# A change to a kernel

A Trainium2 kernel in raw Bass for eight cores. Each change is traced through the code before it is run; then its result is given, and at the end why.

## The inputs

From the reference program:

~~~python
D_MODEL = 1024
BATCH = 1
SEQ = 512
DEPTH = 1
CTX_LEN = 256
GRID_W = 64
A_HEADS = 8
A_DH = 64
A_DV = 2 * A_DH
A_WIDTH = A_HEADS * A_DV
H_HEADS = 8
H_DK = 128
H_DV = 128
H_WIDTH = H_HEADS * H_DV
CHUNK = 64
Q_BLOCK = 128
ROPE_BASE = 10000.0
EPS = 1e-6
IN_COLS = (
    ("attn_k", A_HEADS * 2 * A_DH),
    ("attn_v", A_WIDTH),
    ("hgrn_i", H_WIDTH),
    ("hgrn_f_fwd", H_HEADS * H_DK),
    ("hgrn_f_bwd", H_HEADS * H_DK),
    ("attn_q", A_HEADS * 2 * A_DH),
    ("hgrn_q", H_HEADS * H_DK),
    ("attn_z", A_WIDTH),
    ("hgrn_z", H_WIDTH),
    ("merge_gate", 2 * D_MODEL),
)
IN_WIDTH = (4 * A_HEADS * A_DH + A_WIDTH + H_WIDTH + 3 * H_HEADS * H_DK
            + A_WIDTH + H_WIDTH + 2 * D_MODEL)
kernel_name = "hybrid_diffattn_hgrn2_dit_layer"
_drawn_inputs = setup_inputs
def setup_inputs(seed: int = 0) -> dict:
    key = jax.random.key(seed)
    ks = jax.random.split(key, 24)
    D = D_MODEL
    def nrm(k, shape, s):
        return jax.random.normal(k, shape, jnp.float32) * s
    return {
        "x": nrm(ks[0], (BATCH, SEQ, D), 1.0),
        "c": nrm(ks[1], (BATCH, D), 1.0),
        "ctx": nrm(ks[2], (BATCH, CTX_LEN, D), 1.0),
        "c_ctx": nrm(ks[3], (D,), 1.0),
        "w_mod": nrm(ks[4], (DEPTH, D, 3 * D), D ** -0.5),
        "b_mod": nrm(ks[5], (DEPTH, 3 * D), 0.02),
        "norm_gain": 1.0 + nrm(ks[6], (DEPTH, D), 0.02),
        "w_in": nrm(ks[7], (DEPTH, D, IN_WIDTH), D ** -0.5),
        "q_norm_gain": 1.0 + nrm(ks[8], (DEPTH, A_DH), 0.02),
        "k_norm_gain": 1.0 + nrm(ks[9], (DEPTH, A_DH), 0.02),
        "lambda_q1": nrm(ks[10], (DEPTH, A_DH), 0.1),
        "lambda_k1": nrm(ks[11], (DEPTH, A_DH), 0.1),
        "lambda_q2": nrm(ks[12], (DEPTH, A_DH), 0.1),
        "lambda_k2": nrm(ks[13], (DEPTH, A_DH), 0.1),
        "subln_gain": 1.0 + nrm(ks[14], (DEPTH, A_DV), 0.02),
        "hgrn_lb_fwd": nrm(ks[15], (DEPTH + 1, H_HEADS * H_DK), 0.5),
        "hgrn_lb_bwd": nrm(ks[16], (DEPTH + 1, H_HEADS * H_DK), 0.5),
        "hgrn_norm_gain": 1.0 + nrm(ks[17], (DEPTH, H_DV), 0.02),
        "w_br_attn": nrm(ks[18], (DEPTH, A_WIDTH, D), A_WIDTH ** -0.5),
        "w_br_hgrn": nrm(ks[19], (DEPTH, H_WIDTH, D), H_WIDTH ** -0.5),
        "w_out": nrm(ks[20], (DEPTH, D, D), D ** -0.5),
    }
def setup_inputs(seed=0):
    import zlib
    import numpy as np
    out = dict(_drawn_inputs(seed))
    spreads = {}
    factors = {'b_mod': 3.099,
     'norm_gain': 7.153,
     'q_norm_gain': 8.0,
     'k_norm_gain': 8.0,
     'lambda_q1': 8.0,
     'lambda_q2': 4.428,
     'subln_gain': 8.0,
     'hgrn_lb_fwd': 8.0,
     'hgrn_lb_bwd': 8.0,
     'hgrn_norm_gain': 8.0}
    for name, (base, spread) in spreads.items():
        noise = np.random.default_rng([zlib.crc32(name.encode()), seed]).standard_normal(out[name].shape)
        drawn = base * np.exp(spread * noise) if base else spread * noise
        out[name] = jnp.asarray(drawn.astype(out[name].dtype))
    for name, factor in factors.items():
        out[name] = (out[name] * factor).astype(out[name].dtype)
    return out
~~~

## The kernel

This version passes the check below. Parts that the changes do not touch are left out, as marked.

~~~python
from contextlib import ExitStack
import concourse.bass as bass
from concourse import mybir
F32 = mybir.dt.float32
F32R = mybir.dt.float32r
I32 = mybir.dt.int32
ALU = mybir.AluOpType
ACT = mybir.ActivationFunctionType
AX = mybir.AxisListType
CORES = 8
P = 128
D = 1024
# ... lines 13 to 15 left out
T = TL + TC
# ... lines 17 to 20 left out
HEADS = 8
DH = 64
HO = HEADS * TOK
LEVELS = 6
UC = 256
RING = 3
SLOTS = 3
# ... lines 28 to 31 left out
COL = {"k": 0, "v": 1024, "i": 2048, "f": 3072, "b": 4096, "q": 5120, "hq": 6144, "zA": 7168, "zH": 8192,
       "gA": 9216, "gH": 10240}
SMALL = {}
_at = 0
for _n, _w in (("cc", 2 * KB), ("bm", 3 * KB), ("ng", KB), ("lb", 4 * HEADS), ("parts", 2), ("ident", P),
               ("gH", 1), ("gA", 1), ("gq", 1), ("gk", DH), ("sel", TOK), ("cosl", 4 * DH), ("sinl", 4 * DH),
               ("coso", TOK), ("sino", TOK), ("pairs", P), ("rot", P), ("mf", NEAR), ("mb", NEAR)):
    SMALL[_n] = slice(_at, _at + _w)
    _at += _w
SMALL_COLS = _at
SMALL_FIRST = SMALL["gH"].start
def units_of(*names):
    return [(m, u) for m in names for u in range(D // UC)]
MOD = [("mod", u) for i in range(D // UC) for u in (i, D // UC + i)]
TAIL = units_of("v", "wbh", "wba", "wo")
# ... lines 47 to 101 stand in the diff
SPLIT = [n for n, (m, u) in enumerate(UNITS) if m in ("fb", "k") or (m, u) in OWN]
FIRST_TAIL = SPLIT.index(UNITS.index(TAIL[0]))
BEGIN = len(MOD) + 1
RAW = []
for _n, _unit in enumerate(UNITS):
    _t = _n - (len(UNITS) - len(TAIL))
    if _n < BEGIN:
        RAW.append((0, 1, 2, RING, 0, 1, 2, RING, 0)[_n])
    elif _t >= 0 and _t % 4 == 3:
# ... lines 111 to 119 stand in the diff
    if m >= FIRST_TAIL:
        return m - FIRST_TAIL in (2, 6, 8, 13)
    return False
LOWER = {True: [m for m in range(len(SPLIT)) if lower_on_pool(m)],
         False: [m for m in range(len(SPLIT)) if not lower_on_pool(m)]}
class Chain:
    def __init__(self, eng, sem):
        self.eng, self.sem, self.n = eng, sem, 0
    def __call__(self, ins):
        self.n += 1
        ins.then_inc(self.sem, 1)
        self.eng.wait_ge(self.sem, self.n)
def hybrid_layer(nc, a, out):
    with ExitStack() as ctx:
# ... lines 134 to 136 left out
        def place(name, shape, dt=F32, offset=None):
# ... lines 138 to 140 left out
            if offset is None:
# ... lines 142 to 148 left out
        qbd = place("qbd", [P, HEADS, P])
        hq = place("hq", [P, HO])
# ... lines 151 to 153 left out
        zg = {"zH": place("zH_out", [P, HO]), "zA": place("zA_out", [P, HO]), "gH": hq,
              "gA": small[:, SMALL["pairs"].start:SMALL["pairs"].start + HO]}
# ... lines 156 to 158 left out
        lbd = place("lbd", [P, 2, HEADS])
        om = place("om", [P, 2, HEADS])
# ... lines 161 to 167 left out
        nmax = place("nmax", [P, HEADS])
        esum = place("esum", [P, HEADS])
        coef = place("coef", [P, HEADS])
# ... lines 171 to 185 left out
        wsplit = [place(f"wsplit{i}", [P, 2, KB, UC], F32R) for i in range(SLOTS)]
# ... lines 187 to 223 left out
        KT = top[0]
        xt = place("xt", [P, TILES, D])
        qsq, qroot, qu, qcos, qsin, qr = (place(n, [P, HO], offset=KT + 2048 * i) for i, n in enumerate(
# ... lines 227 to 230 left out
        kT = place("kT", [P, HEADS, T], offset=KT)
        sumA = [place(f"sumA{k}", [P, HEADS, 2, TOK], F32R, offset=o) for k, o in enumerate(
# ... lines 233 to 252 left out
        sig_c, sc_ready, mod_final = sem("sig_c"), sem("sc_ready"), sem("mod_final")
# ... lines 254 to 259 left out
        silu_ready, kp_ready = sem("silu_ready"), sem("kp_ready")
# ... lines 261 to 279 left out
        def unit_source(n):
            what, u = UNITS[n]
            if what == "fb":
                m, c0, w = a["w_fb"], u * UC, UC
            elif what == "mod":
# ... lines 285 to 296 left out
        def index(*unit):
            return UNITS.index(unit)
        def split_index(*unit):
            return SPLIT.index(index(*unit))
        def split_buffer(m):
            return wsplit[SLOT[m]] if m < FIRST_TAIL else wtail[(m - FIRST_TAIL) % len(wtail)]
        def lo_wait(eng, m):
            pool = lower_on_pool(m)
            eng.wait_ge(lo_pool if pool else lo_dve, LOWER[pool].index(m) + 1)
        def split_wait(eng, m):
            what, u = UNITS[SPLIT[m]]
            if what == "k":
                eng.wait_ge(kblk_ready, 3 * u + 3)
            elif what == "fb":
                eng.wait_ge(b_ready, u + 1)
            else:
                eng.wait_ge(prod_ready, OWN.index((what, u)) + 1)
        def own_wait(eng, what):
            eng.wait_ge(joined, OWN.index((what, 3)) + 1)
        block = ctx.enter_context(nc.Block())
        @block.sync
        def _(sp):
# ... lines 319 to 323 left out
            for n in range(len(UNITS)):
# ... lines 325 to 327 left out
                if before is not None:
                    if before in SPLIT:
                        lo_wait(sp, SPLIT.index(before))
                    elif before in PLAIN:
                        sp.wait_ge(plain_used, PLAIN.index(before) + 1)
                    else:
                        sp.wait_ge(gacc_ready, UNITS[before][1] + 1)
                if RAW[n] >= RING and n >= len(MOD):
# ... lines 336 to 338 left out
                if UNITS[n] == MOD[-1]:
# ... lines 340 to 342 left out
                if UNITS[n] == ("v", 0):
                    sp.wait_ge(hk_ready, 2 * TILES)
                    sp.dma_start(xo[:], a["x_own"]).then_inc(xo_in, 16)
            for i, ks in enumerate((slice(0, 6), slice(6, KB))):
# ... lines 347 to 352 left out
        def _(pe):
# ... lines 354 to 358 left out
            def product(what, u, both):
                o = OWN.index((what, u))
                m = split_index(what, u)
                if (what, u) == ("hq", 0):
                    pe.wait_ge(own_ready, 1)
                lo_wait(pe, m)
                if o >= 2:
                    pe.wait_ge(prod_copied, o - 1)
                dst = ps[3 + o % 2][:, 0:UC]
                for k in range(KB):
                    mm(dst, both(k), split_buffer(m)[:, 0, k, :], start=(k == 0), stop=False)
                    last = mm(dst, both(k), split_buffer(m)[:, 1, k, :], start=False, stop=(k == KB - 1))
                last.then_inc(prod_ready, 1)
            def mod_product(u):
                o = OWN.index(("mod", u))
                m = split_index("mod", u)
                lo_wait(pe, m)
                if o >= 2:
                    pe.wait_ge(prod_copied, o - 1)
                dst = ps[3 + o % 2][0:4, 0:UC]
                for k in range(KB):
                    cond = ccs[:, k, :, :].rearrange("p a c -> p (a c)")
                    mm(dst, cond, split_buffer(m)[:, 0, k, :], start=(k == 0), stop=False)
                    last = mm(dst, cond, split_buffer(m)[:, 1, k, :], start=False, stop=(k == KB - 1))
                last.then_inc(prod_ready, 1)
            def mod_join(u):
# ... lines 385 to 390 stand in the diff
                              c["parts"][0:4, :], start=True, stop=True)
                last.then_inc(joined, 1)
            def join(what, u):
                o = OWN.index((what, u))
                pe.wait_ge(prod_copied, o + 1)
                if what == "v":
                    for cb in range(2):
                        j = 2 * u + cb
                        for part in range(2):
                            last = mm(ps[6][:, j * TOK:(j + 1) * TOK],
                                      prod_v[:, o % 2, (2 * cb + part) * P:(2 * cb + part + 1) * P], c["sel"],
                                      start=(part == 0), stop=(part == 1))
                    last.then_inc(joined, 1)
                    return
                if (what, u) == ("hq", 0):
                    pe.wait_ge(mod_final, 4)
                    pe.wait_ge(tables_in, 16)
                elif u == 0:
                    pe.wait_ge(own_free, FINISHED.index(what))
# ... lines 410 to 417 left out
            def scan_values(u):
                n = index("i", u)
                raw_wait(pe, n)
                if u == 0:
                    pe.wait_ge(own_free, FINISHED.index("i"))
# ... lines 423 to 428 left out
            def attention_values(u):
                o = OWN.index(("v", u))
                m = split_index("v", u)
# ... lines 432 to 441 left out
            def gate_f_block(h, k):
                def toks(part):
                    return hT[:, k, part, :].rearrange("p (a b) -> p a b", b=TC)[:, 0::2, :]
                w = split_buffer(split_index("fb", h))
                return mm3(ps[0].rearrange("p (a b) -> p a b", b=TC), w[:, 0, k, 0:P], w[:, 1, k, 0:P],
                           toks(0), toks(1), k == 0, k == KB - 1)
            def gate_b_block(h, k, bank, t):
                w = split_buffer(split_index("fb", h))
                return mm3(PS[:, bank, 0:t.stop - t.start], w[:, 0, k, P:UC], w[:, 1, k, P:UC],
                           hT[:, k, 0, t], hT[:, k, 1, t], k == 0, k == KB - 1)
            def gate_f_logits(h):
                lo_wait(pe, split_index("fb", h))
# ... lines 454 to 463 left out
            def first_gates(k):
                if k == 0:
                    lo_wait(pe, split_index("fb", 0))
                h_wait(pe, k)
                last = gate_f_block(0, k)
                if k == KB - 1:
                    last.then_inc(f_ready, 1)
                gate_b_block(0, k, 1, slice(0, TL))
                last = gate_b_block(0, k, 2, slice(TL, T))
                if k == KB - 1:
                    last.then_inc(b_ready, 1)
# ... lines 475 to 487 left out
                    last = mm(dst, kb[:, s, b_at[t]], qdec[:, s, 1, :], start=t not in f_at, stop=True)
                last.then_inc(at_ready, 1)
            def x_transposes(t):
                pe.wait_ge(diag_ready, t // 2 + 1)
                if t >= 2:
                    pe.wait_ge(xT_copied, t - 1)
                b = 5 * (t % 2)
                for k in range(KB):
                    last = mm(two(b)[:, k * P:(k + 1) * P], xt[:, t, k * P:(k + 1) * P], rms_diag[:, t, :],
                              start=True, stop=True)
                last.then_inc(xT_ready, 1)
            x_transposes(0)
# ... lines 500 to 528 stand in the diff
            def key_block(i):
                j, bk = divmod(i, 3)
                m = split_index("k", j)
                if bk == 0:
                    lo_wait(pe, m)
                if i >= 3:
                    pe.wait_ge(kblk_copied, i - 2)
                elif i == 0:
                    pe.wait_ge(f_copied, HEADS)
                    pe.wait_ge(b_copied, HEADS)
                w = split_buffer(m)
                for t in range(2):
                    tok = slice((2 * bk + t) * P, (2 * bk + t + 1) * P)
# ... lines 542 to 545 left out
            def key_transposes(i):
# ... lines 547 to 549 left out
                else:
                    pe.wait_ge(at_copied, HEADS)
# ... lines 552 to 556 left out
            def intra(st):
# ... lines 558 to 562 left out
                for h in range(HEADS):
# ... lines 564 to 566 left out
            for what, *at in STEPS:
# ... lines 568 to 573 left out
                elif what == "own":
                    product(*at, own_h)
                elif what == "join":
                    join(*at)
# ... lines 578 to 581 left out
                elif what == "kT":
# ... lines 583 to 585 left out
                elif what == "qss":
                    pe.wait_ge(mod_final, 4)
                    pe.wait_ge(own_free, FINISHED.index("q") + 1)
# ... lines 589 to 614 left out
            def scores(h):
# ... lines 616 to 618 left out
                mm(ps[b], qbd[:, h, :], kT[:, h, 0:512], start=True, stop=True)
                mm(ps[b + 1][:, 0:T - 512], qbd[:, h, :], kT[:, h, 512:T], start=True, stop=True).then_inc(s_ready, 1)
# ... lines 621 to 633 left out
            for d in range(KB):
                if d > 0:
                    scores(d)
                if d == 6:
                    pe.wait_ge(own_free, FINISHED.index("gv"))
# ... lines 639 to 650 left out
            def keep_clock(n):
                for _ in range(n):
# ... lines 653 to 656 left out
            weights_T(HEADS - 1)
            scan_values(1)
            pe.wait_ge(wTh_ready, HEADS)
            pe.wait_ge(wTl_ready, HEADS)
# ... lines 661 to 666 left out
            for u in range(4):
                attention_values(u)
                if u > 0:
                    join("v", u - 1)
            join("v", 3)
            pe.wait_ge(yl_ready, 1)
            for u in range(4):
                product("wbh", u, lambda k: yHL[:, k, :, :].rearrange("p a t -> p (a t)"))
                if u == 0:
                    norm_sums(1)
                else:
                    join("wbh", u - 1)
            join("wbh", 3)
            for what, src, n in (("wba", yAL, 2), ("wo", mHL, 3)):
# ... lines 681 to 683 left out
                for u in range(4):
                    product(what, u, lambda k: src[:, k, :, :].rearrange("p a t -> p (a t)"))
                    if u > 0:
                        join(what, u - 1)
                join(what, 3)
        @block.scalar
        def _(act):
            link = Chain(act, act_chain)
            f = nc.scalar.activation
            def split_hi(m):
                n = SPLIT[m]
                raw_wait(act, n)
                j = m - FIRST_TAIL
                if j == 1:
                    act.wait_ge(plain_used, len(PLAIN))
                elif 0 <= j < len(wtail):
                    act.wait_ge(sum_ready, KB + {0: 3, 2: 6}.get(j, KB))
                elif m >= FIRST_TAIL:
                    split_wait(act, m - len(wtail))
# ... lines 703 to 712 stand in the diff
                act.wait_ge(prod_ready, o + 1)
                if o >= 2:
                    act.wait_ge(joined, o - 1)
                if what == "v":
                    dst, src = prod_v[:, o % 2, :], ps[3 + o % 2]
                else:
                    dst, src = prod[rows, o % 2, :], ps[3 + o % 2][rows, 0:UC]
                f(dst, src, ACT.Copy).then_inc(prod_copied, 1)
            act.wait_ge(small_in, 16)
            f(modT[:, 0:KB, :], cc, ACT.Sigmoid).then_inc(sig_c, 1)
            def squares(i):
                act.wait_ge(x_in[i], 16)
                for t in (2 * i, 2 * i + 1):
                    link(f(sqx[:], xt[:, t, :], ACT.Square, accum_out=ssx[:, t:t + 1]))
                act.sem_inc(ssx_ready, 1)
            def xT_copy(t):
                act.wait_ge(xT_ready, t + 1)
                f(xnT[:, :, 0, t * P:(t + 1) * P], two(5 * (t % 2)).rearrange("p (k t) -> p k t", k=KB),
                  ACT.Copy).then_inc(xT_last, 1)
            def modulate(k):
                act.wait_ge(mod_final, k // 2 + 1)
                act.wait_ge(xT_copied, 4)
                act.wait_ge(xT_last, 2)
                if k >= 4:
                    h_wait(act, k - 4)
                src = xnT[:, k, 0, :]
                f(htmp[:, k % 4, 0:TL], src[:, 0:TL], ACT.Identity, scale=modT[:, KB + k, 0:1], bias=modT[:, k, 0:1])
                f(htmp[:, k % 4, TL:T], src[:, TL:T], ACT.Identity, scale=modT[:, KB + k, 1:2],
                  bias=modT[:, k, 1:2]).then_inc(h_ready, 1)
            def mod_hi(o):
                split_hi(split_index(*MOD[o]))
# ... lines 744 to 778 stand in the diff
                s = h % 2
                if h >= 2:
                    act.wait_ge(at_ready, h - 1)
                act.wait_ge(f_ready, h + 1)
                f(gate_k[:, 0, h * TOK:(h + 1) * TOK], ps[0][:, 0:TOK], ACT.Sigmoid, scale=-1.0)
                f(kf[:, s, :], ps[0][:, TOK:512], ACT.Sigmoid, scale=-1.0).then_inc(f_copied, 1)
            def gate_copy_b(h):
                s = h % 2
                act.wait_ge(b_ready, h + 1)
                f(gate_k[:, 1, h * TOK:(h + 1) * TOK], two(1)[:, 0:TOK], ACT.Sigmoid, scale=-1.0)
                f(kb[:, s, :], two(1)[:, TOK:T], ACT.Sigmoid, scale=-1.0).then_inc(b_copied, 1)
            def at_copy(h):
                act.wait_ge(at_ready, h + 1)
# ... lines 792 to 795 left out
            def finish(what):
                own_wait(act, what)
                if what == "q":
                    f(qr[:], ps[7], ACT.Copy)
                    f(qsq[:], ps[7], ACT.Square).then_inc(own_free, 1)
                elif what in ("gA", "gH"):
                    f(zg[what][:], ps[7], ACT.Sigmoid).then_inc(own_free, 1)
                else:
                    if what != "hq":
                        act.wait_ge(silu_ready, ("hq", "zH", "zA").index(what))
                    f(silu_in[:], ps[7], ACT.Copy)
                    link(f((hq if what == "hq" else zg[what])[:], ps[7], ACT.Sigmoid))
                    act.sem_inc(zsig_ready, 1)
                    act.sem_inc(own_free, 1)
            def halves(ap, l, which):
                return ap.rearrange("p (n two b) -> p n two b", two=2, b=1 << l)[:, :, which, :]
            def mix(st):
                act.wait_ge(levels_ready, st + 1)
                if st == 0:
                    act.wait_ge(silu_ready, 1)
                    f(mixQ[:], hq[:], ACT.Copy).then_inc(mix_ready, 1)
                    return
                l = st - 1
                act.wait_ge(mix_used, st)
                for dst, src, side in ((mixQ, gate_q, 0), (mixK, gate_k, 1)):
                    f(halves(dst[:], l, 1 - side), halves(src[:, 0, :], l, 1 - side), ACT.Copy)
                    last = f(halves(dst[:], l, side), halves(src[:, 1, :], l, side), ACT.Copy)
                last.then_inc(mix_ready, 1)
            def key_copy(i):
                act.wait_ge(kblk_ready, i + 1)
                if i >= 2:
                    act.wait_ge(u_ready, i - 1)
                elif i == 0:
                    act.wait_ge(at_ready, HEADS)
                f(raw2[:, i % 2, 0, :], ps[i % 3], ACT.Copy)
                f(raw2[:, i % 2, 1, :], ps[i % 3], ACT.Square).then_inc(kblk_copied, 1)
            def kT_copy(i):
                act.wait_ge(kT_ready, i + 1)
                if i == 0:
                    act.wait_ge(qbd_ready, 1)
                j, bk = divmod(i, 3)
                f(kT[:, 2 * j:2 * j + 2, bk * 2 * P:(bk + 1) * 2 * P],
                  ps[6].rearrange("p (h t) -> p h t", h=2), ACT.Copy).then_inc(kT_copied, 1)
            for what, *at in STEPS:
                if what == "f":
                    gate_copy_f(*at)
                    if at[0] == 1:
                        act.wait_ge(lam_ready, 1)
# ... lines 844 to 853 stand in the diff
                    at_copy(*at)
                elif what == "k":
# ... lines 856 to 863 stand in the diff
                    mix(at[0] + 1)
                elif what == "qss":
                    act.wait_ge(qss_ready, 1)
                    f(qroot[:], ps[5], ACT.Sqrt, scale=1.0 / DH, bias=epsv[:, 0:1]).then_inc(qroot_ready, 1)
            def hkh_copy(t):
                act.wait_ge(hk_ready, 2 * t + 1)
                f(hk[:, :, 0, t, :], two(2 * (2 * t % 3)).rearrange("p (k t) -> p k t", k=KB),
                  ACT.Copy).then_inc(hkh_copied, 1)
            for t in range(TILES):
                hkh_copy(t)
                if t in (2, 4):
                    kT_copy(9 + t // 2)
# ... lines 876 to 888 left out
            def sum_copy(n):
                act.wait_ge(sum_ready, n + 1)
                if n == KB:
                    act.wait_ge(s_ready, HEADS)
                if n < KB:
                    f(sumH[:, n, :], ps[n % 2], ACT.Copy).then_inc(sum_copied, 1)
                else:
                    f(sumA[n - KB][:, :, 0, :], ps[n % 2].rearrange("p (h t) -> p h t", h=HEADS),
# ... lines 897 to 906 left out
            wT_hi(HEADS - 1)
# ... lines 908 to 920 left out
            for d in range(KB):
                sum_copy(KB + d)
                if d == 2:
                    split_hi(FIRST_TAIL)
                elif d == 4:
                    branch_copy(0, 7)
                    split_hi(FIRST_TAIL + 1)
                elif d == 5:
                    branch_root(0)
                    split_hi(FIRST_TAIL + 2)
            copies = {3: ["v0"], 4: ["v1"], 5: ["v2"], 6: ["v3"], 8: ["wbh1", "wbh2"], 9: ["wbh3"], 10: ["wba0"],
                      11: ["wba1"], 13: ["wba2", "wba3"], 15: ["wo0", "wo1", "wo2", "wo3"]}
            for j in range(3, len(TAIL)):
                split_hi(FIRST_TAIL + j)
                if j == 3:
                    upper(yHL, yH, 1)
                elif j == 7:
                    branch_copy(1, 6)
                    prod_copy("wbh", 0)
# ... lines 940 to 942 left out
                for unit in copies.get(j, ()):
                    prod_copy(unit[:-1], int(unit[-1]))
                if j == 13:
                    upper(mHL, mT, 3)
        @block.vector
        def _(dve):
            link = Chain(dve, dve_chain)
            v = nc.vector
            def bc(ap, shape):
                return ap.to_broadcast(shape)
            def split_lo(m):
                n = SPLIT[m]
                dve.wait_ge(hi_ready, m + 1)
# ... lines 956 to 965 stand in the diff
            v.memset(lamv[:], 1.0)
            dve.wait_ge(small_in, 16)
            lbs = c["lb"].rearrange("p (d l h) -> p d l h", d=2, l=2)
            v.tensor_tensor(lbd[:], lbs[:, :, 1, :], lbs[:, :, 0, :], ALU.subtract).then_inc(lb_ready, 1)
            dve.wait_ge(sig_c, 1)
            link(v.tensor_tensor(cc, cc, modT[:, 0:KB, :], ALU.mult))
            link(v.tensor_copy(ccs[:, :, 0, :], cc))
            v.tensor_tensor(ccs[:, :, 1, :], cc, ccs[:, :, 0, :].bitcast(F32), ALU.subtract).then_inc(sc_ready, 1)
            def weighted(dst, w, k):
                if k == 0:
                    return v.tensor_scalar(dst, w, cc[:, 0, 0:1], None, ALU.mult)
                return v.scalar_tensor_tensor(dst, w, cc[:, k, 0:1], dst, ALU.mult, ALU.add)
            def mod_finish(i):
# ... lines 979 to 985 left out
                v.tensor_tensor(modT[:, sc, :], modT[:, sc, :], bc(c["ng"][:, sh].unsqueeze(2), [P, 2, 2]),
                                ALU.mult).then_inc(mod_final, 1)
            def h_parts(k):
                dve.wait_ge(h_ready, k + 1)
                v.tensor_copy(hT[:, k, 0, :], htmp[:, k % 4, :]).then_inc(h_hi, 1)
                dve.wait_ge(h_hi, k + 1)
                v.tensor_tensor(hT[:, k, 1, :], htmp[:, k % 4, :], hT[:, k, 0, :].bitcast(F32),
                                ALU.subtract).then_inc(h_lo, 1)
# ... lines 994 to 998 left out
            def xT_copy(t):
                dve.wait_ge(xT_ready, t + 1)
                v.tensor_copy(xnT[:, :, 0, t * P:(t + 1) * P], two(5 * (t % 2)).rearrange("p (k t) -> p k t", k=KB)
                              ).then_inc(xT_copied, 1)
            def mod_lo(o):
                split_lo(split_index(*MOD[o]))
            x_diag(0)
            mod_lo(0)
            xT_copy(0)
            xT_copy(1)
            x_diag(1)
            mod_lo(1)
            xT_copy(2)
# ... lines 1012 to 1037 stand in the diff
            cosl = c["cosl"].rearrange("p (t d) -> p t d", d=DH)
            sinl = c["sinl"].rearrange("p (t d) -> p t d", d=DH)
            g = c["gk"].unsqueeze(1)
            v.tensor_tensor(cosl, cosl, bc(g, [P, 4, DH]), ALU.mult)
            for lo, src in ((0, 16), (16, 0), (32, 48), (48, 32)):
                v.tensor_tensor(sinl[:, :, lo:lo + 16], sinl[:, :, lo:lo + 16], bc(g[:, :, src:src + 16], [P, 4, 16]),
                                ALU.mult)
            v.tensor_scalar(gqs[:], c["gq"], DH ** -0.5, None, ALU.mult)
            v.tensor_scalar(gAs[:], c["gA"], 1.0 - LAM_INIT, None, ALU.mult)
            dve.wait_ge(lam_in, 16)
            lam = lamq
            link(v.tensor_tensor(lam[:, 0:4:2, :], lam[:, 0:4:2, :], lam[:, 1:4:2, :], ALU.mult))
            v.tensor_reduce(lame[:], lam[:, 0:4:2, :], AX.X, ALU.add).then_inc(lam_ready, 1)
            def decays_f(h):
# ... lines 1052 to 1067 left out
            def decays_b(h):
                s, o = h % 2, slice(h * TOK, (h + 1) * TOK)
                dve.wait_ge(b_copied, h + 1)
                omb = om[:, 1, h:h + 1]
                K, F, C = kb[:, s, :], keep, cum
                v.tensor_scalar(gate_k[:, 1, o], gate_k[:, 1, o], omb, None, ALU.mult)
                v.scalar_tensor_tensor(K[:, 0:NEAR], K[:, 0:NEAR], omb, c["mb"], ALU.mult, ALU.mult)
                link(v.tensor_scalar(K[:, NEAR:], K[:, NEAR:], omb, None, ALU.mult))
                v.tensor_scalar(gate_f[:, 1, o], gate_k[:, 1, o], -1.0, 1.0, ALU.mult, ALU.add)
                link(v.tensor_scalar(F[:], K, -1.0, 1.0, ALU.mult, ALU.add))
                Ff, Fb = gate_f[:, 0, o], gate_f[:, 1, o][:, ::-1]
                v.tensor_tensor_scan(qcum[:, 0, :], Ff, Ff, 1.0, ALU.mult, ALU.min)
                v.tensor_tensor_scan(qcum[:, 1, ::-1], Fb, Fb, 1.0, ALU.mult, ALU.min)
                link(v.tensor_tensor_scan(C[:, 1:KB_N + 1], F[:], F[:], 1.0, ALU.mult, ALU.min))
                v.tensor_tensor(K, K, C[:, 0:KB_N], ALU.mult)
                if h == 0:
                    dve.wait_ge(silu_ready, 1)
                if h >= 2:
                    dve.wait_ge(at_ready, h - 1)
                v.tensor_tensor(qdec[:, s, :, :], qcum[:], bc(hq[:, o].unsqueeze(1), [P, 2, TOK]),
                                ALU.mult).then_inc(kp_ready, 1)
            def by_head(ap):
                return ap.rearrange("p (h t) -> p h t", h=HEADS)
            def maps(ap):
                return ap.rearrange("p (g d) -> p g d", d=DH)
            def finish(what):
                dve.wait_ge(zsig_ready, ("hq", "zH", "zA").index(what) + 1)
                dst = hq if what == "hq" else zg[what]
                v.tensor_tensor(dst[:], silu_in[:], dst[:], ALU.mult).then_inc(silu_ready, 1)
                if what == "hq":
                    dve.wait_ge(silu_ready, 1)
            def intra_pick(st):
# ... lines 1100 to 1102 left out
                v.copy_predicated(by_head(AT[0:TOK, 0, :]), bc(masks[:, st:st + 1, :], [TOK, HEADS, TOK]),
# ... lines 1104 to 1109 left out
            def key_norm(i):
# ... lines 1111 to 1120 left out
                    v.tensor_tensor(maps(kn[:, s, :]), maps(unit_k[:]), bc(c["gk"].unsqueeze(1), [P, 8, DH]),
                                    ALU.mult).then_inc(kn_ready, 1)
                    return
                for t in range(2):
                    at = slice(t * UC, (t + 1) * UC)
                    uu = unit_k[:, at].rearrange("p (g a b d) -> p g a b d", a=2, b=2, d=16)
                    rr = rotp[:, at].rearrange("p (g a b d) -> p g a b d", a=2, b=2, d=16)
                    sn = sinl[:, 2 * bk + t, :].rearrange("p (a b d) -> p a b d", a=2, b=2)
                    for b_ in range(2):
                        v.tensor_tensor(rr[:, :, :, b_, :], uu[:, :, :, 1 - b_, :],
                                        bc(sn[:, :, b_, :].unsqueeze(1), [P, 4, 2, 16]), ALU.mult)
                    last = v.tensor_tensor(maps(cosp[:, at]), maps(unit_k[:, at]),
                                           bc(cosl[:, 2 * bk + t:2 * bk + t + 1, :], [P, 4, DH]), ALU.mult)
# ... lines 1134 to 1159 stand in the diff
                    dve.wait_ge(qroot_ready, 1)
                    link(v.reciprocal(qroot[:], qroot[:]))
                    v.scalar_tensor_tensor(qu[:], qr[:], gqs[:, 0:1], qroot[:], ALU.mult,
                                           ALU.mult).then_inc(qu_ready, 1)
                    dve.wait_ge(lame_ready, 1)
                    link(v.tensor_tensor(lamv[TOK:P, :], lame[TOK:P, 1:2], lame[TOK:P, 0:1], ALU.subtract))
                    v.tensor_scalar(lamv[TOK:P, :], lamv[TOK:P, :], -LAM_INIT, None, ALU.add)
                elif what == "qrot":
                    dve.wait_ge(qrot_ready, 1)
                    link(v.tensor_tensor(by_head(qsin[:]), by_head(ps[5]), bc(c["sino"].unsqueeze(1), [P, HEADS, TOK]),
                                         ALU.mult))
                    dve.wait_ge(qcos_ready, 1)
                    for m in range(2):
# ... lines 1173 to 1197 left out
            def gate_sums(us, ks):
                for k in ks:
                    for u in us:
                        if k == 0:
                            raw_wait(dve, index("gv", u))
                        last = weighted(gacc[:, u, :], wraw[RAW[index("gv", u)]][:, k, :], k)
# ... lines 1204 to 1221 left out
            wT_lo(HEADS - 1)
# ... lines 1223 to 1237 left out
            first = FIRST_TAIL
            for k in range(KB):
                sum_low(k)
                if k == 2:
                    split_lo(first)
                elif k == 4:
                    split_lo(first + 1)
                elif k == 5:
                    branch_norm(0, yH, c["gH"], zg["zH"])
            split_lo(first + 3)
            lower(yHL, yH, 1)
            for j in (4, 5, 7):
                split_lo(first + j)
            branch_norm(1, yA, gAs[:, 0:1], zg["zA"])
            lower(yAL, yA, 2)
            split_lo(first + 9)
            own_wait(dve, "wbh")
            v.tensor_tensor(mH[:], ps[7], zg["gH"][:], ALU.mult).then_inc(own_free, 1)
            for j in (10, 11, 12):
                split_lo(first + j)
            own_wait(dve, "wba")
            link(v.tensor_tensor(mT[:], ps[7], zg["gA"][:], ALU.mult))
# ... lines 1260 to 1262 left out
            for j in (14, 15):
                split_lo(first + j)
            for bank, ks in ((7, slice(0, 6)), (6, slice(6, KB))):
                dve.wait_ge(joined, OWN.index(("wo", 3 if bank == 6 else 2)) + 1)
# ... lines 1267 to 1273 left out
        def _(pool):
# ... lines 1275 to 1279 left out
            def split_lo(m):
                n = SPLIT[m]
                pool.wait_ge(hi_ready, m + 1)
                s = split_buffer(m)
                g.tensor_tensor(s[:, 1, :, :], wraw[RAW[n]][:], s[:, 0, :, :].bitcast(F32),
                                ALU.subtract).then_inc(lo_pool, 1)
# ... lines 1286 to 1297 left out
            def levels_start():
                pool.wait_ge(kp_ready, HEADS)
                link(g.tensor_tensor(mixK[:], gate_k[:, 0, :], gate_k[:, 1, :], ALU.add))
                pool.sem_inc(levels_ready, 1)
                for d in range(2):
                    last = g.tensor_tensor(gate_q[:, d, :], hq[:], gate_f[:, d, :], ALU.mult)
# ... lines 1304 to 1324 left out
            for what, *at in STEPS:
# ... lines 1326 to 1331 left out
                elif what == "qss":
                    pool.wait_ge(tables_in, 16)
                    pool.wait_ge(qu_ready, 1)
                    g.tensor_tensor(qcos[:].rearrange("p (h t) -> p h t", h=HEADS),
                                    qu[:].rearrange("p (h t) -> p h t", h=HEADS),
                                    c["coso"].unsqueeze(1).to_broadcast([P, HEADS, TOK]), ALU.mult
# ... lines 1338 to 1343 left out
            for m in range(FIRST_TAIL, len(SPLIT)):
                if lower_on_pool(m):
                    split_lo(m)
# ... lines 1347 to 1351 left out
    after = np.arange(first + TOK, TL // 2)
# ... lines 1353 to 1393 left out
def kernel(x, c, ctx, c_ctx, w_mod, b_mod, norm_gain, w_in, q_norm_gain, k_norm_gain, lambda_q1, lambda_k1, lambda_q2,
# ... lines 1395 to 1414 left out
    by_pair = [v.reshape(D, HEADS, 1, P) for v in (wf, wb)]
# ... lines 1416 to 1418 left out
    for r in range(CORES):
        order, turned, ahead = core_order(r)
        orders.append(order[:TOK])
# ... lines 1422 to 1424 left out
        parts = {"cc": np.stack([columns(np.asarray(c)[0]), columns(c_ctx)], 2).reshape(P, -1),
                 "bm": columns(np.asarray(b_mod)[0]), "ng": columns(np.asarray(norm_gain)[0]),
                 "lb": np.stack([lbb, lbf] if turned else [lbf, lbb], 1).reshape(P, -1),
                 "gH": np.asarray(hgrn_norm_gain).reshape(P, 1), "gA": np.asarray(subln_gain).reshape(P, 1),
# ... lines 1429 to 1437 left out
        in_maps.append({"small": small, "masks": masks, "lam": lam,
# ... lines 1439 to 1446 left out
~~~

## The check

Each version is built for the chip and then run in the instruction-level simulator with its race detector on. The run must end, and the outputs must be finite and agree with the reference within bounds. A version can fail by a data race, a semaphore race, a deadlock, NaN or inf, wrong values, a read of memory that it has not written, or a refusal by the build. The simulator fills memory that was never written with NaN and refuses most reads of bytes that still belong to an earlier tile.

## Change 1, to the kernel above

~~~diff
--- before.py
+++ after.py
@@ -47,55 +47,84 @@
 OWN = MOD + units_of("hq", "q", "zH", "zA", "gA", "gH") + TAIL
 FINISHED = ("hq", "q", "zH", "zA", "gA", "gH", "gv", "i", "wbh", "wba", "wo")
 def first_steps():
-    steps, waiting, own = [], [], iter(units_of("hq", "q", "zH", "zA", "gA", "gH"))
+    steps, own = [], iter(units_of("hq", "q", "zH", "zA", "gA", "gH"))
+    split, waiting = iter(units_of("hq", "q", "zH", "zA", "gA", "gH")), []
     def step(*what):
         steps.append(what)
+    def flush():
         while waiting:
-            steps.append(("join",) + waiting.pop())
+            step("join", *waiting.pop())
     def product():
+        flush()
         what = next(own)
         step("own", *what)
         waiting.append(what)
-    for h in range(2):
-        step("f", h)
-        step("b", h)
-    for _ in range(5):
-        product()
+    def split_next():
+        what = next(split, None)
+        if what is not None:
+            step("split", *what)
+    step("split", "fb", 1)
+    split_next()
+    step("f", 0)
+    step("b", 0)
+    step("decays_f", 0)
+    split_next()
+    step("f", 1)
+    step("b", 1)
+    step("decays_f", 1)
+    split_next()
+    product()
+    split_next()
+    product()
+    step("split", "fb", 2)
+    product()
+    product()
+    flush()
+    step("decays_b", 0)
+    split_next()
+    step("split", "fb", 3)
     for h in range(2, HEADS):
         step("f", h)
+        flush()
         step("scan", h - 2)
+        if h == 2:
+            step("decays_b", 1)
+        else:
+            step("decays_f", h - 1)
+            step("decays_b", h - 1)
         product()
-        if h < 4:
-            product()
+        split_next()
         step("b", h)
+        flush()
         product()
+        split_next()
+        step("split", *(("fb", h + 2) if h + 2 < HEADS else ("k", h + 2 - HEADS)))
         if h == 4:
             step("qss")
         if h == 5:
             step("qrot")
     step("scan", HEADS - 2)
+    step("decays_f", HEADS - 1)
+    step("decays_b", HEADS - 1)
     for i in range(KBLOCKS):
         step("k", i)
+        flush()
         if i == 1:
             step("scan", HEADS - 1)
-        if i % 3 == 2:
+        if i % 3 != 1:
             product()
+            split_next()
+        if i % 3 == 2 and i < 6:
+            step("split", "k", i // 3 + 2)
         if i >= 2:
-            steps.append(("kT", i - 2))
+            step("kT", i - 2)
         if 2 <= i < 2 + LEVELS + 1:
             step("intra", i - 2)
-    product()
-    steps.append(("join",) + waiting.pop())
+    flush()
     return steps
 STEPS = first_steps()
-UNITS = MOD[:2] + [("fb", 0)] + MOD[2:]
-for _s in STEPS:
-    if _s[0] == "b" and _s[1] > 0:
-        UNITS.append(("fb", _s[1]))
-    elif _s[0] == "own":
-        UNITS.append(_s[1:])
-    elif _s[0] == "k" and _s[1] % 3 == 0:
-        UNITS.append(("k", _s[1] // 3))
+UNITS = MOD[:4] + [("fb", 0)] + MOD[4:]
+UNITS += [_s[1:] for _s in STEPS if _s[0] == "split"]
 UNITS += units_of("gv", "i")
 UNITS += TAIL
 PLAIN = [n for n, (m, u) in enumerate(UNITS) if m == "i"]
@@ -111,9 +140,16 @@
         RAW.append(RING if _t == 3 else RING + 1)
     else:
         RAW.append((_n - len(MOD) - max(_t, 0) // 4) % RING)
-SLOT = [0, 1, 2, 0, 1, 0, 1, 0, 1] + [m % SLOTS for m in range(FIRST_TAIL - BEGIN)]
+def slot_of(what, u):
+    if what == "mod":
+        return MOD.index((what, u)) % 2
+    if what in ("fb", "k"):
+        return 0 if u % 2 else 2
+    if what == "hq":
+        return (1, 2, 0, 1)[u]
+    return 1
+SLOT = [slot_of(*UNITS[n]) for n in SPLIT[:FIRST_TAIL]]
 SLOT_BEFORE = [max((p for p in range(m) if SLOT[p] == SLOT[m]), default=None) for m in range(FIRST_TAIL)]
-SLOT_NEXT = {p: m for m, p in enumerate(SLOT_BEFORE) if p is not None}
 BEFORE = [max((m for m in range(n) if RAW[m] == RAW[n]), default=None) for n in range(len(UNITS))]
 def lower_on_pool(m):
     what, u = UNITS[SPLIT[m]]
@@ -385,6 +421,8 @@
                 o = OWN.index(("mod", u))
                 pair = o // 2
                 pe.wait_ge(prod_copied, o + 1)
+                if pair > 0:
+                    pe.wait_ge(mod_final, pair)
                 for cb in range(2):
                     j = 8 * pair + 2 * (2 * (o % 2) + cb)
                     last = mm(ps[7][:, j:j + 2], prod[0:4, o % 2, cb * P:(cb + 1) * P],
@@ -500,29 +538,29 @@
             x_transposes(1)
             pe.wait_ge(sc_ready, 1)
             mod_product(MOD[0][1])
+            mod_join(MOD[0][1])
             x_transposes(2)
             x_transposes(3)
             mod_product(MOD[1][1])
-            mod_join(MOD[0][1])
+            mod_join(MOD[1][1])
             x_transposes(4)
             x_transposes(5)
-            mod_join(MOD[1][1])
+            mod_product(MOD[2][1])
+            mod_join(MOD[2][1])
+            mod_product(MOD[3][1])
             first_gates(0)
+            mod_join(MOD[3][1])
             first_gates(1)
-            mod_product(MOD[2][1])
-            mod_product(MOD[3][1])
-            mod_join(MOD[2][1])
-            mod_join(MOD[3][1])
             mod_product(MOD[4][1])
-            first_gates(2)
-            first_gates(3)
             mod_product(MOD[5][1])
             mod_join(MOD[4][1])
+            first_gates(2)
             mod_join(MOD[5][1])
             mod_product(MOD[6][1])
-            first_gates(4)
+            first_gates(3)
             mod_product(MOD[7][1])
             mod_join(MOD[6][1])
+            first_gates(4)
             mod_join(MOD[7][1])
             for k in range(5, KB):
                 first_gates(k)
@@ -703,10 +741,6 @@
                 elif SLOT_BEFORE[m] is not None:
                     split_wait(act, SLOT_BEFORE[m])
                 f(split_buffer(m)[:, 0, :, :], wraw[RAW[n]][:], ACT.Copy).then_inc(hi_ready, 1)
-            def next_hi(*unit):
-                m = SLOT_NEXT.get(split_index(*unit))
-                if m is not None:
-                    split_hi(m)
             def prod_copy(what, u):
                 o = OWN.index((what, u))
                 rows = slice(0, 4 if what == "mod" else P)
@@ -744,35 +778,33 @@
             squares(0)
             mod_hi(0)
             squares(1)
+            prod_copy(*MOD[0])
             mod_hi(1)
-            prod_copy(*MOD[0])
             squares(2)
             prod_copy(*MOD[1])
+            mod_hi(2)
+            xT_copy(4)
+            mod_hi(3)
+            xT_copy(5)
+            prod_copy(*MOD[2])
+            modulate(0)
             split_hi(split_index("fb", 0))
-            xT_copy(4)
-            xT_copy(5)
-            modulate(0)
             modulate(1)
-            mod_hi(2)
-            mod_hi(3)
-            prod_copy(*MOD[2])
+            prod_copy(*MOD[3])
             mod_hi(4)
-            prod_copy(*MOD[3])
             mod_hi(5)
+            prod_copy(*MOD[4])
             modulate(2)
             modulate(3)
-            prod_copy(*MOD[4])
             mod_hi(6)
             prod_copy(*MOD[5])
             mod_hi(7)
+            prod_copy(*MOD[6])
             modulate(4)
-            prod_copy(*MOD[6])
             modulate(5)
             prod_copy(*MOD[7])
             modulate(6)
             modulate(7)
-            split_hi(BEGIN)
-            split_hi(BEGIN + 1)
             act.wait_ge(lb_ready, 1)
             f(om[:], lbd[:], ACT.Sigmoid).then_inc(om_ready, 1)
             def gate_copy_f(h):
@@ -844,10 +876,10 @@
                         f(lame[:], lame[:], ACT.Exp).then_inc(lame_ready, 1)
                 elif what == "b":
                     gate_copy_b(*at)
-                    next_hi("fb", *at)
                 elif what == "own":
                     prod_copy(*at)
-                    next_hi(*at)
+                elif what == "split":
+                    split_hi(split_index(*at))
                 elif what == "join" and at[1] == 3:
                     finish(at[0])
                 elif what == "scan":
@@ -856,8 +888,6 @@
                     key_copy(*at)
                     if at[0] == 1:
                         mix(0)
-                    if at[0] % 3 == 2:
-                        next_hi("k", at[0] // 3)
                 elif what == "kT":
                     kT_copy(*at)
                 elif what == "intra" and at[0] < LEVELS:
@@ -956,10 +986,6 @@
                 s = split_buffer(m)
                 v.tensor_tensor(s[:, 1, :, :], wraw[RAW[n]][:], s[:, 0, :, :].bitcast(F32),
                                 ALU.subtract).then_inc(lo_dve, 1)
-            def next_lo(*unit):
-                m = SLOT_NEXT.get(split_index(*unit))
-                if m is not None and not lower_on_pool(m):
-                    split_lo(m)
             v.memset(epsv[:], EPS)
             v.memset(ones[:], 1.0)
             v.memset(qbd[:], 0.0)
@@ -1012,26 +1038,24 @@
             xT_copy(3)
             x_diag(2)
             mod_finish(0)
-            split_lo(split_index("fb", 0))
-            h_parts(0)
-            h_parts(1)
             mod_lo(2)
             mod_lo(3)
+            h_parts(0)
+            split_lo(split_index("fb", 0))
+            h_parts(1)
             mod_lo(4)
             mod_finish(1)
             mod_lo(5)
             h_parts(2)
             h_parts(3)
             mod_lo(6)
+            mod_lo(7)
             mod_finish(2)
-            mod_lo(7)
             h_parts(4)
             h_parts(5)
             mod_finish(3)
             h_parts(6)
             h_parts(7)
-            split_lo(BEGIN)
-            split_lo(BEGIN + 1)
             h_wait(dve, KB - 1)
             v.memset(cum[:, 0:1], 1.0)
             dve.wait_ge(tables_in, 16)
@@ -1134,26 +1158,19 @@
                 link(last)
                 v.tensor_tensor(kn[:, s, :], cosp[:], rotp[:], ALU.add).then_inc(kn_ready, 1)
             for what, *at in STEPS:
-                if what == "f":
+                if what == "decays_f":
                     decays_f(*at)
-                elif what == "b":
-                    next_lo("fb", *at)
-                    if at[0] > 1:
-                        decays_b(*at)
-                elif what == "own":
-                    next_lo(*at)
+                elif what == "decays_b":
+                    decays_b(*at)
+                elif what == "split":
+                    split_lo(split_index(*at))
                 elif what == "join" and at[1] == 3:
                     if at[0] in ("hq", "zH", "zA"):
                         finish(at[0])
-                    if at[0] == "hq":
-                        decays_b(0)
-                        decays_b(1)
                 elif what == "k":
                     key_squares(*at)
                     if at[0] > 0:
                         key_norm(at[0] - 1)
-                    if at[0] % 3 == 2:
-                        next_lo("k", at[0] // 3)
                 elif what == "intra":
                     intra_pick(*at)
                 elif what == "qss":
~~~

### Trace

1. The diff, hunk by hunk.
 - `first_steps`: new order with explicit "split", "decays_f" and "decays_b" steps and a `flush()` for joins. Key blocks now take a product on `i % 3 != 1`.
 - `UNITS`: `fb 0` moves after `MOD[:4]`, and the rest follows the split steps.
 - `SLOT`: given by `slot_of`; `SLOT_NEXT` is removed.
 - `mod_join`: new `pe.wait_ge(mod_final, pair)`.
 - PE opening: mod products, joins and `first_gates` are re-ordered over banks 0-4 and 7.
 - ACT: `next_hi` is removed, the opening is re-ordered, and `split_hi` runs on a "split" step.
 - DVE: the same for `next_lo` and `split_lo`; decays run on their own steps.

2. Split order. `split_lo` waits `hi_ready >= m + 1`, so ACT and DVE must go through SPLIT in index order. The opening runs mod 0-3, fb0, mod 4-7 on both engines. That is m = 0 to 8, matching `MOD[:4] + [("fb", 0)] + MOD[4:]`. After that, both walk the "split" steps that built `UNITS`. Counts: 24 own units, fb1 to fb7 and k0 to k3; the `split` iterator gives 4 + 1 + 12 + 7 = 24. The orders agree.

3. The dropped `not lower_on_pool(m)` guard: could DVE and Pool now both lower one unit? `lower_on_pool` ends with `return False` for every m below FIRST_TAIL, and all "split" steps lie below it. No double lowering.

4. Slots. mod7 is m = 8, slot 1; fb1 is m = 9, slot 0, after mod6; hq0 is slot 1, after mod7. hq1 takes slot 2 after fb0 and waits `b_ready >= 1`. hq2 takes slot 0 after fb1. fb2 follows hq1, fb3 follows hq2, and k0 follows fb6. k2 follows k0 and waits `kblk_ready >= 3`. In each case `split_hi` stands after the step that retires the earlier tenant, and `split_wait` guards it. The DVE write to half 1 follows `hi_ready`, so it inherits the guard.

5. Raw ring. n = 0..8 use slots 0,1,2,3,0,1,2,3,0; n = 9 gives (9-8)%3 = 1, whose earlier tenant is n = 5. SP waits `lo_wait` of that tenant, and lowering runs in UNITS order. No cycle follows.

6. Opening. PE runs product 0, join 0, transposes 2 and 3, product 1, join 1, transposes 4 and 5, product 2, join 2.
 - Join 0 needs `prod_copied` 1; ACT's `prod_copy(*MOD[0])` stands before `mod_hi(1)` and needs only product 0.
 - Join 2 needs `mod_final >= 1`. DVE's `mod_finish(0)` stands before `mod_lo(2)` and follows joins 0 and 1. Bank 7 is thus not written while DVE reads pair 0.
 - `first_gates(0)` needs fb0 lowered and part 0. ACT reaches `modulate(0)` after `prod_copy(*MOD[2])`, whose product stands earlier on PE. Banks 0 and 1 are free by then because `modulate` waits `xT_last >= 2`.
 - Last trip: join 7 needs `prod_copied` 8, after ACT's `modulate(5)`, which needs `mod_final` 3. `mod_finish(2)` needs join 5, already issued.
 The opening makes progress.

7. Early heads. `gate_copy_f(2)` waits `at_ready >= 1`, that is scan 0, which needs decays_b 0. DVE's decays_b 0 follows `finish("hq")`, which needs ACT's finish of hq; that stands before ACT's f 2. On PE, scan 0 follows f 2 and no join intervenes that needs a later ACT item. This closes. For h = 3, `flush()` puts join q1 before scan 1 while ACT's f 3 waits `at_ready >= 2`. Join q1 needs only `prod_copy` of q1, which is before f 3 on ACT. It also closes.

8. The key loop, i = 0 and 1. Old code made a product only for `i % 3 == 2`, the first at i = 2, after scan 7. New code gives this sequence: k 0, join zA3, own gA0, split gA1, k 1, join gA0, scan 7. Question: can ACT copy gA0 before scan 7?

9. ACT's k 0 runs `key_copy(0)`: `act.wait_ge(kblk_ready, i + 1)`, then `elif i == 0: act.wait_ge(at_ready, HEADS)`, HEADS = 8. `at_ready` gets one increment per scan, from `last.then_inc(at_ready, 1)`. Scans 0 to 6 give 7; the eighth is scan 7. ACT stands here at 7 of 8.

10. PE in the same place:
 - k 0 completes.
 - Join zA3 passes, since ACT copied zA3 in h = 7.
 - Own gA0 passes: gA0 was split at the end of h = 7 and needs `prod_copied` only up to zA2.
 - k 1 passes, having no wait beyond k0's lowering.
 - Join gA0 has `pe.wait_ge(prod_copied, o + 1)`. That increment comes from ACT's `prod_copy("gA", 0)`, on ACT's own gA0 step behind `key_copy(0)`.
 - Scan 7 stands behind this join on PE.
 ACT therefore waits for scan 7 and PE for ACT's copy.

11. Could another increment free either wait? The only printed `prod_copied` increment is ACT's `prod_copy`, and the engine issues its stream in program order, so the later step cannot overtake. The join has a second block: for u = 0, `own_free >= FINISHED.index("gA")` = 4 needs zA's finish, also behind `key_copy(0)` on ACT. The old order issued scan 7 right after k 1, with nothing waiting between them.

12. Remaining places. kT, intra and the tail come after this point. The gA3 and gH pairs later in the key loop meet no `at_ready` wait. The decays now run back to back; their `link` waits cover `gate_f` and `cum`.

13. Forecast: slots, raw ring, split order and opening hold, and no race is met earlier. At the first key block ACT waits for `at_ready` 8 while PE, before scan 7, waits for gA0's copy. This holds on every schedule, so the version is expected to hang.

Verdict before the run: it deadlocks (chance of passing: 3 in 100).

### Result

The version deadlocked.

~~~text
DeadlockException: Deadlock detected!
simulate(): machine quiescent with 5 timeline(s) still parked — deadlock:
  Core 0: ACT waits for PE, PE waits for ACT.
  Core 0: ACT is stuck at I-3779 (EventSemaphore, just before kernel.py:862): at_ready (Sem148) is 7 and must be >= 8. PE I-1692 (Matmult, kernel.py:526) would add 1, but comes 15 instructions after I-1677, where PE is stuck.
  Core 0: PE is stuck at I-1677 (EventSemaphore, just before kernel.py:451): prod_copied (Sem119) is 24 and must be >= 25. ACT I-3791 (Activation, kernel.py:754) would add 1, but comes 12 instructions after I-3779, where ACT is stuck; 23 more instructions would add to it.
  Core 0: DVE is stuck at I-4604 (EventSemaphore, just before kernel.py:1133): kblk_copied (Sem161) is 0 and must be >= 1. ACT I-3781 (Activation, kernel.py:863) would add 1, but comes 2 instructions after I-3779, where ACT is stuck; 11 more instructions would add to it.
  Core 0: SP is stuck at I-220 (EventSemaphore, just before kernel.py:374): lo_dve (Sem115) is 35 and must be >= 36. DVE I-4609 (TensorTensor, kernel.py:987) would add 1, but comes 5 instructions after I-4604, where DVE is stuck; 20 more instructions would add to it.
  Core 0: PL is stuck at I-5066 (EventSemaphore, just before kernel.py:1295): ssn_ready (Sem162) is 0 and must be >= 1. DVE I-4605 (TensorReduce, kernel.py:1133) would add 1, but comes 1 instruction after I-4604, where DVE is stuck; 11 more instructions would add to it.
~~~

## Trying a fix

Steps 8 to 11 of the trace found this fault. ACT holds `at_ready` at 7 of 8 in `key_copy(0)`; PE holds `prod_copied` at 24 of 25, 8 mod plus 16 own copies, in gA0's join. Scan 7 must be issued before that join, as PE's own steps there otherwise need nothing later.

~~~diff
--- before.py
+++ after.py
@@ -109,7 +109,7 @@
     for i in range(KBLOCKS):
         step("k", i)
-        flush()
         if i == 1:
             step("scan", HEADS - 1)
+        flush()
         if i % 3 != 1:
             product()
~~~

PE now issues k 1 and scan 7 before gA0's join. Key block 0, zA3's join and product gA0 need only earlier ACT steps, so `at_ready` reaches 8, ACT copies gA0 and the join passes. The split steps, and with them `UNITS` and the slots, stay as they are. The remaining risk is a race or a second wait cycle in the later key blocks or the tail, which the first hang hid; their printed waits look satisfiable. Chance of passing: 82 in 100.

The patched version failed with a data race.

~~~text
RaceCondition: Single-core race (core 0)
WRITE(mixQ_109) without proper synchronization with prior op READ(silu_in_111) which is DVE instruction #258, but this WRITE is only synchronized with DVE instructions through #256.
Prior Instruction I-4607 : DVE TensorTensor out=[dt.float32@zA_out_54_set:[[512, 128], [1, 512]]] in=[dt.float32@silu_in_111_set:[[512, 128], [1, 512]], dt.float32@zA_out_54_set:[[512, 128], [1, 512]]] op=AluOpType.mult  update:S[silu_ready]++1
Current Instruction I-3800 : ACT Activation out=[dt.float32@mixQ_109_set:[[512, 128], [1, 512]]] in=[dt.float32@hq_50_set:[[512, 128], [1, 512]], 0, 1, 0] func=ActivationFunctionType.Copy  update:S[mix_ready]++1
~~~

### A second try, on top of the first

The first fault is gone: ACT passed `key_copy(0)` and reached `mix(0)`. The race was behind it. DVE's `finish("zA")` reads `silu_in`, and ACT's Copy of `hq` writes `mixQ`; the report pairs the two, so they evidently share bytes, though their placements are left out. `mix(0)` waits only for `silu_ready` 1, which `finish("hq")` gives; zH gives the second count and zA the third. In the old list five products, then three in each of h = 2 and 3 and two per later head, joined zA3, the sixteenth, before the key loop. Now four products and two in each of six heads leave zA3's join to the `flush()` after k 0, just before `mix(0)` on ACT. The repair must order `mixQ`'s first write after the last read of `silu_in`: a wait for 3. Of the printed `silu_ready` waits, only this one guards that overlay.

~~~diff
--- before.py
+++ after.py
@@ -845,5 +845,5 @@
                 act.wait_ge(levels_ready, st + 1)
                 if st == 0:
-                    act.wait_ge(silu_ready, 1)
+                    act.wait_ge(silu_ready, 3)
                     f(mixQ[:], hq[:], ACT.Copy).then_inc(mix_ready, 1)
                     return
~~~

The third `silu_ready` increment belongs to the very read named in the race, so the write becomes ordered after it. No cycle arises: DVE's zA finish needs `key_copy(0)` and ACT's zA finish, and both stand before k 1 on ACT. The total is exactly three, so the count is reachable. The risk left is another overlay whose order rested on zA or the gates finishing earlier, in left-out placements of the key loop or the tail. Chance of passing: 80 in 100.

The patched version passed the check.

The first run confirms that placing scan 7 before gA0's join ends the deadlock; the last confirms both hunks together, the second untested alone, and the patched version was not run on a chip. Both cure. The wait for 3 ends at the named read, so it adds no more order than needed. Given up is a little freedom: gA0's join follows scan 7, `mix(0)` follows zA's finish. The overlay rests on the report, its placements being left out. The second try says that `mix(0)` waited only for `silu_ready` 1; it also waits for `levels_ready` 1, which Pool gives after `kp_ready` 8, that is after DVE's decays_b 7. In the changed order that step stands before DVE's finish of zA, so this wait did not cover the read either.

## Why change 1 failed

Two rules decide the case. An engine meets its waits in program order, so two engines hang when each holds the increment the other needs behind its own wait; this comes from the code and the first message. In the original kernel k 0, k 1 and scan 7 were consecutive, so no product or join stood among them. The same waits would hang a chip; the Trainium skill's hang-debugging page lists unsatisfiable semaphore waits as a cause.

The second rule comes from the code and the race report: a write over shared bytes must be ordered after their last read, and a count that was given before that read does not order it. Before the change zA3's join stood in h = 6, so DVE finished zA before decays_b 7, and `mix(0)`'s wait for `levels_ready` 1, which rests on `kp_ready` 8, ordered the write after the read. The change put the join behind decays_b 7, and no other wait of `mix(0)` took over. Chip: not run.

The trace in hindsight. The forecast was right, and by the real cause. Steps 8 to 10 decided it, and they hold. Step 11's second block, `own_free` >= 4, recounts correctly, though the message stops at the earlier `prod_copied` wait.

The `lo_dve` value of 35 equals 9 opening units, fb1 to fb7, k0, k1 and 17 own units, so it agrees with the split steps of step 2 up to that point, and the run shows that the opening of step 6 makes progress. Step 6's account of `mod_finish` and step 12's of the decays rest partly on left-out lines.

The trace named no second fault. Step 12 looked past the hang for `at_ready` waits, but did not ask what else the later join of zA3 moved. The first try's run showed it: the finish of zA had moved behind decays_b 7 on DVE, so neither wait at the head of `mix(0)` covered it. The patched version passed with both mended.

To carry over. When products and their joins are moved among other steps of a list that several engines walk, check each join against the copy it waits for: the copying engine must not first meet a wait whose increment stands behind that join on the joining engine.
